# A change to a kernel

A Trainium2 kernel in Tile. Each change is traced through the code before it is run; then its result is given, and at the end why.

## The inputs

From the reference program:

~~~python
D_MODEL = 1024
BATCH = 1
SEQ = 512
DEPTH = 1
GRID_W = 64
CTX_LEN = 256
N_MIXERS = 2
N_A_LAYERS = (DEPTH + N_MIXERS - 1) // N_MIXERS
N_B_LAYERS = DEPTH // N_MIXERS
POOL_WINDOWS = (2, 4, 8, 16)
POOL_GROUPS = 4
POOL_GROUP_DIM = D_MODEL // POOL_GROUPS
NA_HEADS = 16
NA_HEAD_DIM = D_MODEL // NA_HEADS
WIN_H = 8
WIN_W = 16
COL_BAND = 2 * WIN_W
D_FF = 2816
CONV_W = 3
ADA_CHUNKS = 6
EPS = 1e-6
NEG_INF = -1e30
DEPTH_2 = 2
CHUNK = 64
Q_BLOCK = 128
N_HEADS = 16
HEAD_DIM = 64
D_ATT = N_HEADS * HEAD_DIM
SSM_GROUP = 16
D_SSM = D_MODEL
N_GROUPS = D_SSM // SSM_GROUP
STATE = 64
_FF_RAW = -(-8 * D_MODEL // 3)
D_FF_2 = -(-_FF_RAW // 256) * 256
N_FOX = (DEPTH_2 + 1) // 2
N_S5 = DEPTH_2 // 2
DT_MIN = 1e-3
DT_MAX = 1e-1
_drawn_inputs = setup_inputs
def setup_inputs(seed=0):
    out = dict(first_inputs(seed))
    for name, value in second_inputs(seed + 1).items():
        if name != "x":
            out[name + "_2"] = value
    return out
def setup_inputs(seed=0):
    import zlib
    import numpy as np
    out = dict(_drawn_inputs(seed))
    spreads = {}
    factors = {'ffn_conv_b': 3.846,
     'fox_q_gain_2': 4.061,
     'fox_k_gain_2': 4.102,
     's5_lam_re_2': 200.0,
     'mix_post_gain_2': 2.757,
     'ffn_post_gain_2': 3.717,
     's5_log_dt_2': 37.28,
     's5_lam_im_2': 34.456,
     's5_b_re_2': 48.048,
     's5_b_im_2': 48.224,
     's5_c_re_2': 48.864,
     's5_c_im_2': 48.12}
    for name, (base, spread) in spreads.items():
        noise = np.random.default_rng([zlib.crc32(name.encode()), seed]).standard_normal(out[name].shape)
        drawn = base * np.exp(spread * noise) if base else spread * noise
        out[name] = jnp.asarray(drawn.astype(out[name].dtype))
    for name, factor in factors.items():
        out[name] = (out[name] * factor).astype(out[name].dtype)
    return out
~~~

## The kernel

This version passes the check below. Parts that the changes do not touch are left out, as marked.

~~~python
from contextlib import ExitStack
import numpy as np
import concourse.bass as bass
import concourse.tile as tile
from concourse import mybir
from concourse._compat import with_exitstack
F32 = mybir.dt.float32
F32R = mybir.dt.float32r
I32 = mybir.dt.int32
AF = mybir.ActivationFunctionType
ALU = mybir.AluOpType
PSUM = bass.MemoryType.PSUM
S = 512
D = 1024
KD = 8
# ... lines 16 to 18 left out
NW = 8
RAW = 3
NSLOT = 51
HALF = 256
# ... lines 23 to 31 left out
class Weights:
    def __init__(self, k, units):
        self.k, self.units = k, units
        self.nd = self.np = self.ng = self.freed = 0
        self.raw, self.ready = [], []
        self.limit = len(units)
    def dma(self):
        while self.nd < min(len(self.units), self.limit) and self.nd - self.np < RAW:
            ap = self.units[self.nd]
            t = self.k.wp.tile([128, 1024], F32, name="raw", tag="raw", bufs=RAW)
            t = t[:, :ap.shape[1]]
            self.k.nc.sync.dma_start(t, ap)
            self.raw.append(t)
            self.nd += 1
    def prep(self):
# ... lines 47 to 50 left out
        hi = self.k.wp.tile([128, 1024], F32R, name="whi", tag="whi", bufs=NW)[:, :n]
        lo = self.k.wp.tile([128, 1024], F32R, name="wlo", tag="wlo", bufs=NW)[:, :n]
        nc.scalar.activation(hi, t, AF.Copy)
        nc.vector.tensor_tensor(lo, t, hi.bitcast(F32), op=ALU.subtract)
# ... lines 55 to 57 left out
    def fill(self):
        while self.np < min(len(self.units), self.limit, self.freed + NW):
            self.prep()
    def get(self):
        assert self.ready, "weights not ready"
        self.ng += 1
        return self.ready.pop(0)
# ... lines 65 to 68 left out
class Kern:
    def __init__(self, ctx, tc, a):
        self.tc, self.nc, self.a, self.ctx = tc, tc.nc, a, ctx
        nc = self.nc
        self.cp = ctx.enter_context(tc.tile_pool(name="cp", bufs=1))
        self.wp = ctx.enter_context(tc.tile_pool(name="wp", bufs=1))
        self.xp = ctx.enter_context(tc.tile_pool(name="xp", bufs=1))
        self.pp = ctx.enter_context(tc.tile_pool(name="pp", bufs=8, space=PSUM))
        self.sp = None
        self.dram = ctx.enter_context(tc.tile_pool(name="dr", bufs=1, space=bass.MemoryType.DRAM))
        self.bg = []
    def ps(self, name="ps"):
        return self.pp.tile([128, 512], F32, name=name, tag="ps", bufs=8)
    def s(self, name="s", dt=F32):
        return self.sp.tile([128, 512], dt, name=name, tag="s")
    def small(self, shape, name, dt=F32, bufs=2):
        return self.cp.tile(shape, dt, name=name, tag=name, bufs=bufs)
    def col(self, name, i):
        if name == "g2p":
            return self.g2p[:, i:i + 1]
        o, w = _COLS[name]
        assert i < w
        return self.cols[:, o + i:o + i + 1]
    def cslice(self, name):
        o, w = _COLS[name]
        return self.cols[:, o:o + w]
# ... lines 95 to 99 left out
    def split(self, src, hi, lo):
        self.nc.scalar.activation(hi, src, AF.Copy)
        self.nc.vector.tensor_tensor(lo, src, hi.bitcast(F32), op=ALU.subtract)
    def consts(self):
# ... lines 104 to 108 left out
        self.ones = self.cp.tile([128, 2], F32, name="ones")
# ... lines 110 to 116 left out
    def sums(self, ps, ssq, tts):
        for t in tts:
            self.nc.tensor.matmul(ps[:, t:t + 1], ssq[:, t * 128:(t + 1) * 128], self.ones[:, 0:1],
                                  start=True, stop=True)
    def rsqrt(self, src, n, out, mean, eps):
# ... lines 122 to 126 left out
        ts, tt, stt = nc.vector.tensor_scalar, nc.vector.tensor_tensor, nc.vector.scalar_tensor_tensor
# ... lines 128 to 148 left out
    def boundary(self, fin, post, pre, nxt):
# ... lines 150 to 153 left out
        ssq = self.s("ssq")
        H = (slice(0, HALF), slice(HALF, S))
        def evac(m, h, ps):
            c = slice(0, S) if h is None else H[h]
            pc = slice(0, S) if h is None else slice(0, HALF)
# ... lines 159 to 171 left out
        last = list(range(KD - sk, KD))
# ... lines 173 to 177 left out
        sps = self.ps("sums")
        bps = self.ps("bc")
# ... lines 180 to 200 left out
        ssq2 = self.s("ssq2")
        if nxt is not None:
            nxt.begin()
            uh = [self.s("uh", F32R) for _ in range(KD)]
            ul = [self.s("ul", F32R) for _ in range(KD)]
# ... lines 206 to 274 left out
    def rs_bc(self, rs):
# ... lines 276 to 278 left out
        self.nc.scalar.activation(t, p, AF.Copy)
        return t
class FFN:
# ... lines 282 to 285 left out
    def begin(self):
        k = self.k
        self.gu = [k.w.get() for _ in range(4)]
        self.gp = [k.ps("grp") for _ in range(4)]
    def group(self, kk, h):
        c = slice(0, S) if h is None else (slice(0, HALF), slice(HALF, S))[h]
        uh, ul = self.u
        for (wh, wl), p in zip(self.gu, self.gp):
            w = slice(kk * 128, (kk + 1) * 128)
            self.k.mm3(p[:, c], wh[:, w], wl[:, w], uh[kk][:, c], ul[kk][:, c], kk == 0, kk == KD - 1)
    def up(self, wu, p):
        uh, ul = self.u
        for kk in range(KD):
            w = slice(kk * 128, (kk + 1) * 128)
            self.k.mm3(p, wu[0][:, w], wu[1][:, w], uh[kk], ul[kk], kk == 0, kk == KD - 1)
    def evac(self, m, pg, pv, quick):
        k, nc = self.k, self.k.nc
        h = k.s("h")
        if self.conv:
            acc = []
            for j, p in ((0, pg), (22, pv)):
                t = k.s("cv")
                nc.scalar.activation(t, p, AF.Identity, bias=k.col("conv_b", j + m),
                                     scale=k.col("conv_w", 44 + j + m))
                nc.vector.scalar_tensor_tensor(t[:, 1:S], p[:, 0:S - 1], k.col("conv_w", j + m), t[:, 1:S],
                                               op0=ALU.mult, op1=ALU.add)
                nc.vector.scalar_tensor_tensor(t[:, 0:S - 1], p[:, 1:S], k.col("conv_w", 88 + j + m),
                                               t[:, 0:S - 1], op0=ALU.mult, op1=ALU.add)
                acc.append(t)
            g = k.s("gl")
            nc.scalar.activation(g, acc[0], AF.Gelu_apprx_tanh)
            v = acc[1]
        else:
# ... lines 319 to 321 left out
            nc.scalar.activation(g, t, AF.Silu)
# ... lines 323 to 326 left out
        k.split(h, hh, hl)
        self.h.append((hh, hl))
    def dthunk(self, w, p, j, c, n):
        def f():
            hh, hl = self.h[j]
            ws = slice(j * 128, (j + 1) * 128)
            self.k.mm3(p, w[0][:, ws], w[1][:, ws], hh[:, c], hl[:, c], j == 0, j == n - 1)
        return f
    def run(self):
# ... lines 336 to 338 left out
        for part, n in enumerate(PARTS):
# ... lines 340 to 346 left out
            for i, m in enumerate(ms):
                pg, pv = k.ps("pg"), k.ps("pv")
                self.up(k.w.get(), pg)
                self.up(k.w.get(), pv)
                if part == 0 and i == 0 and not self.conv:
                    self.rsb = k.rs_bc(self.rs)
                pend.append((m, pg, pv))
# ... lines 354 to 360 left out
            y = [k.s("yp") for _ in range(KD)] if part == 0 else self.y
            def yev(mm, p):
                if part == 0:
                    nc.scalar.activation(y[mm], p, AF.Copy)
# ... lines 365 to 367 left out
            w0, w1 = k.w.get(), k.w.get()
            p0, p1 = k.ps("py"), k.ps("py")
            c = slice(0, S)
# ... lines 371 to 376 left out
            for mm in range(2, KD):
                w = k.w.get()
                p = k.ps("py")
                for j in range(n):
                    self.dthunk(w, p, j, c, n)()
                yev(mm, p)
            self.y = y
        self.skew = 4
        self.fw = {}
    def thunks(self, m, h, p):
        k = self.k
        if m not in self.fw:
            self.fw[m] = k.w.get()
        n = PARTS[-1]
        c = slice(0, S) if h is None else (slice(0, HALF), slice(HALF, S))[h]
        pc = slice(0, S) if h is None else slice(0, HALF)
        return [self.dthunk(self.fw[m], p[:, pc], j, c, n) for j in range(n)]
    def retire(self, m):
        if m < KD - self.skew:
            self.k.w.retire(1)
        elif m == KD - 1:
            self.k.w.retire(self.skew)
    def fin(self):
        return Fin(self)
class Fin:
    def __init__(self, f):
        self.f, self.skew, self.y = f, f.skew, f.y
    def psum(self, m):
        return self.f.k.ps()
    def thunks(self, m, h, p):
        return self.f.thunks(m, h, p)
    def retire(self, m):
        self.f.retire(m)
    def evac(self, y, c, ps, pc):
        self.f.k.nc.vector.tensor_tensor(y[:, c], y[:, c], ps[:, pc], op=ALU.add)
# ... lines 412 to 656 stand in the diff
        self.skew, self.y = 4, None
        self.w, self.p, self.done = {}, {}, {}
    def psum(self, m):
        if m not in self.p:
            self.p[m] = self.k.ps("po")
        return self.p[m]
    def mv(self, t, h):
        if not self.perm:
            return t if h is None else t[:, h * HALF:(h + 1) * HALF]
        if h is None:
            return t
        return t.rearrange("p (t j) -> p t j", t=8)[:, :, h * 32:(h + 1) * 32]
    def thunks(self, m, h, p, n=KD):
        if m not in self.w:
            self.w[m] = self.k.w.get()
        wh, wl = self.w[m]
        out = p if h is None else p[:, 0:HALF]
        def f(kk):
            ws = slice(kk * 128, (kk + 1) * 128)
            zh, zl = self.z[kk]
            self.k.mm3(out, wh[:, ws], wl[:, ws], self.mv(zh, h), self.mv(zl, h), kk == 0, kk == KD - 1)
        n0 = self.done.get(m, 0) if h is None else 0
        r = [lambda kk=kk: f(kk) for kk in range(n0, n)]
        if h is None:
            self.done[m] = n
        return r
    def retire(self, m):
        if m < KD - self.skew:
            self.k.w.retire(1)
        elif m == KD - 1:
            self.k.w.retire(self.skew)
    def evac(self, y, c, ps, pc):
        if self.perm:
            nj = (pc.stop - pc.start) // 8
            o = y[:, c].rearrange("p (j t) -> p j t", t=8)
            i = ps[:, pc].rearrange("p (t j) -> p j t", j=nj)
            self.k.nc.scalar.activation(o, i, AF.Copy)
        else:
            self.k.nc.scalar.activation(y[:, c], ps[:, pc], AF.Copy)
class Fox:
# ... lines 697 to 699 left out
    def begin(self):
        k = self.k
        self.gu = [k.w.get() for _ in range(4)]
        self.gp = [k.ps("grp") for _ in range(4)]
    def group(self, kk, h):
        uh, ul = self.u
        mm = self.k.nc.tensor.matmul
        for t in ((0, 1), (2, 3))[h] if h is not None else range(4):
            tc = slice(t * 128, (t + 1) * 128)
            for c in range(2):
                wh, wl = self.gu[2 * c + kk // 4]
                ws = slice((kk % 4) * 256, (kk % 4 + 1) * 256)
                out = self.gp[t][:, c * 256:(c + 1) * 256]
                first, last = kk == 0, kk == KD - 1
                mm(out, uh[kk][:, tc], wh[:, ws], start=first and c == 0, stop=False, skip_group_check=True)
                mm(out, uh[kk][:, tc], wl[:, ws], start=False, stop=False, skip_group_check=True)
                mm(out, ul[kk][:, tc], wh[:, ws], start=False, stop=last, skip_group_check=True)
# ... lines 717 to 722 left out
    def tok(self, us, t, out, n=256):
        uh, ul = self.u
        tc = slice(t * 128, (t + 1) * 128)
        for kk in range(KD):
            rh, rl = self.wslice(us, kk, n)
            self.k.mm3(out, uh[kk][:, tc], ul[kk][:, tc], rh, rl, kk == 0, kk == KD - 1)
    def chunk(self, nu, ev, n=256):
        st = {}
        def f(t):
            k = self.k
            if t == 0:
                st["u"] = [k.w.get() for _ in range(nu)]
            if n > 256:
                p = k.ps("pc")
                self.tok(st["u"], t, p[:, 0:n], n)
                ev(t, p)
            else:
                if t % 2 == 0:
                    st["p"] = k.ps("pc")
# ... lines 742 to 749 left out
    def qk_ev(self, pr):
        k, nc = self.k, self.k.nc
        def ev(t, p):
            if t == 0:
                self.qr[pr] = [k.s("qr") for _ in range(2)]
            o = self.qr[pr][t // 2][:, (t % 2) * 256:(t % 2 + 1) * 256]
            nc.scalar.activation(o, p, AF.Copy, scale=self.rs[:, t:t + 1])
# ... lines 757 to 759 left out
    def qk_norm(self, pr):
        k, nc = self.k, self.k.nc
        ss = k.small([128, 16], "qss", bufs=2)
        r = k.small([128, 16], "qrn", bufs=2)
# ... lines 764 to 771 left out
        for i in range(2):
            v = qr[i].rearrange("p (a d) -> p a d", d=64)
            nc.vector.tensor_tensor(v, v, r[:, 8 * i:8 * i + 8, None].to_broadcast([128, 8, 64]), op=ALU.mult)
    def qk_tr(self, pr):
        k, nc = self.k, self.k.nc
        qr = self.qr.pop(pr)
        out = []
        for j in range(2):
# ... lines 780 to 783 left out
            hi, lo = k.s("qkh", F32R), k.s("qkl", F32R)
            g = (self.qg8 if j == 0 else k.col("kg", 0))
            nc.scalar.activation(hi, p, AF.Copy, scale=g)
            nc.vector.scalar_tensor_tensor(lo, p, g, hi.bitcast(F32), op0=ALU.mult, op1=ALU.subtract)
            out += [hi, lo]
# ... lines 789 to 810 left out
        nc.scalar.activation(e, e, AF.Exp, scale=-1.0)
        nc.scalar.activation(l, e, AF.Ln, bias=k.ones[0:16, 0:1])
        nc.vector.tensor_tensor(z, z, l, op=ALU.subtract)
        on = k.s("fo")[0:16, :]
        nc.gpsimd.memset(on, 1.0)
        c = k.s("fc")[0:16, :]
        nc.vector.tensor_tensor_scan(c, on, z, 0.0, op0=ALU.mult, op1=ALU.add)
        nc.scalar.activation(e, c, AF.Copy, scale=-1.0)
# ... lines 819 to 825 left out
    SEG = ((0, 0, 128), (0, 128, 384), (1, 0, 384), (2, 0, 512))
# ... lines 827 to 840 left out
        self.bias[h] = b3
    def sc(self, h):
# ... lines 843 to 859 left out
        bias = self.bias.pop(h)
        for b in range(4):
# ... lines 862 to 864 left out
            nc.vector.tensor_tensor_reduce(out=s3[i][:, c0:c1], in0=p3[i][:, o:o + n], in1=bias[i][:, c0:c1],
                                           op0=ALU.add, op1=ALU.max, scale=1.0, scalar=-3.0e38,
                                           accum_out=mx[:, b:b + 1])
            nc.vector.tensor_scalar(nm[:, b:b + 1], mx[:, b:b + 1], -1.0, None, op0=ALU.mult)
            nc.scalar.activation(s3[i][:, c0:c1], s3[i][:, c0:c1], AF.Exp, bias=nm[:, b:b + 1],
                                 accum_out=rsum[:, b:b + 1])
# ... lines 871 to 876 left out
    def tr(self, h):
        k, nc = self.k, self.k.nc
        s3 = self.p.pop(h)
        ps = [k.ps("ptr") for _ in range(3)]
        pt = [k.s("pT") for _ in range(3)]
        for j in range(4):
            i, o = ((0, 0), (1, 0), (2, 0), (1, 384))[j]
            for b in range(j, 4):
                si, c0, _ = self.SEG[b]
# ... lines 886 to 929 left out
    def og_tr(self, g):
        k, nc = self.k, self.k.nc
        og = self.og.pop(g)
        for f in range(2):
# ... lines 934 to 937 left out
            hi, lo = k.s("ogh", F32R), k.s("ogl", F32R)
# ... lines 939 to 942 left out
        self.qr, self.qkT, self.v, self.ck, self.bias = {}, {}, {}, {}, {}
# ... lines 944 to 1014 left out
class S5Prep:
# ... lines 1016 to 1022 left out
        self.first = [self.init0, self.init1, self.init2]
        self.todo = [lambda i=i: self.piece(i) for i in range(18)]
        self.st, self.bc = {}, {}
# ... lines 1026 to 1079 left out
        nc.scalar.activation(sn, sn, AF.Sin, scale=-1.0, bias=self.hpi)
# ... lines 1081 to 1087 left out
    def init2(self):
        k, nc = self.k, self.k.nc
        tt = nc.vector.tensor_tensor
# ... lines 1091 to 1095 left out
        tt(t[1], lre, lre, op=ALU.mult)
        tt(t[2], lim, lim, op=ALU.mult)
        tt(t[1], t[1], t[2], op=ALU.add)
        nc.vector.reciprocal(t[1], t[1])
        tt(t[2], nre, lre, op=ALU.mult)
        tt(t[3], aim, lim, op=ALU.mult)
        tt(t[2], t[2], t[3], op=ALU.add)
        tt(self.zr, t[2], t[1], op=ALU.mult)
        tt(t[2], aim, lre, op=ALU.mult)
        tt(t[3], nre, lim, op=ALU.mult)
        tt(t[2], t[2], t[3], op=ALU.subtract)
        tt(self.zi, t[2], t[1], op=ALU.mult)
    def elem(self, i):
# ... lines 1109 to 1115 left out
        ar, ai = wc[:, 0:256], wc[:, 256:512]
        bc = self.bc.pop(i)
# ... lines 1118 to 1141 left out
        g(q(ar), bb(br), n8(0), op=ALU.mult)
        g(q(t4), bb(bi), n8(1), op=ALU.mult)
        g(ar, ar, t4, op=ALU.subtract)
# ... lines 1145 to 1155 left out
    def mats(self, i):
# ... lines 1157 to 1162 left out
        for h in range(2):
            hr = slice(64 * h, 64 * h + 64)
            for ri, c in ((0, cr), (1, ci)):
                src = c[hr].rearrange("p (r x) -> p r x", r=2)[:, :, 16:144]
# ... lines 1167 to 1175 left out
        ks = k.s("s5ks")[0:16, :].rearrange("p (r h x) -> p r h x", r=2, h=2)
# ... lines 1177 to 1184 left out
        ks = ks.rearrange("p r h x -> p (r h) x")
# ... lines 1186 to 1191 left out
class S5:
# ... lines 1193 to 1232 left out
    def sv(self, m):
# ... lines 1234 to 1247 left out
        tt, gt = nc.vector.tensor_tensor, nc.gpsimd.tensor_tensor
        ar, ai, br, bi = a[:, 0:256], a[:, 256:512], b[:, 0:256], b[:, 256:512]
        tt(ar, vr, c, op=ALU.mult)
        tt(br, vi, s, op=ALU.mult)
        tt(ai, vi, c, op=ALU.mult)
        tt(bi, vr, s, op=ALU.mult)
        tt(ar, ar, br, op=ALU.add)
        tt(ai, ai, bi, op=ALU.subtract)
        nc.vector.tensor_tensor_scan(br, d0, ar, 0.0, op0=ALU.mult, op1=ALU.add)
# ... lines 1257 to 1263 left out
        gt(ar, br, c, op=ALU.mult)
        gt(ai, br, s, op=ALU.mult)
        tt(w1, bi, s, op=ALU.mult)
        tt(w2, bi, c, op=ALU.mult)
# ... lines 1268 to 1294 left out
    def gelu(self, m):
# ... lines 1296 to 1298 left out
        hi, lo = k.s("yh", F32R), k.s("yl", F32R)
# ... lines 1300 to 1303 left out
        for kk in ks:
# ... lines 1305 to 1307 left out
    def glu_ev(self, m, p):
# ... lines 1309 to 1312 left out
        nc.scalar.activation(t, p, AF.Tanh, scale=0.5)
        nc.vector.scalar_tensor_tensor(t, t, 1.0, y, op0=ALU.add, op1=ALU.mult)
        hi, lo = k.s("zh", F32R), k.s("zl", F32R)
        nc.scalar.activation(hi, t, AF.Copy, scale=0.5)
        nc.vector.scalar_tensor_tensor(lo, t, 0.5, hi.bitcast(F32), op0=ALU.mult, op1=ALU.subtract)
# ... lines 1318 to 1384 left out
def ffn_units(up, down):
    u = []
    m = 0
    for p, n in enumerate(PARTS):
        for _ in range(n):
            u += [up[m, 0], up[m, 1]]
            m += 1
        for yy in range(KD):
            u.append(down[p][yy])
    return u
def prestart(k, nxt, pre):
    nc = k.nc
    nxt.begin()
    uh = [k.s("uh", F32R) for _ in range(KD)]
    ul = [k.s("ul", F32R) for _ in range(KD)]
    nxt.u = (uh, ul)
    ssq = k.s("ssq2")
    for i in range(KD):
        g = k.col(*pre(i))
        nc.scalar.activation(uh[i], k.x[i], AF.Copy, scale=g)
        nc.vector.scalar_tensor_tensor(ul[i], k.x[i], g, uh[i].bitcast(F32), op0=ALU.mult, op1=ALU.subtract)
        if i == 0:
            nc.scalar.activation(ssq, k.x[i], AF.Square)
        else:
            q = k.s("sq")
            nc.scalar.activation(q, k.x[i], AF.Square)
            nc.gpsimd.tensor_tensor(ssq, ssq, q, op=ALU.add)
        nxt.group(i, None)
    sp2 = k.ps("sums2")
    k.sums(sp2, ssq, (0, 1, 2, 3))
    nxt.rs = k.small([128, 4], "rs")
# ... lines 1416 to 1418 left out
def body(ctx, tc, a, phases):
    k = Kern(ctx, tc, a)
    units = []
    for ph in phases:
        if ph == "p1":
            units += [a["pool"][i] for i in range(2)]
            units += ffn_units(a["f1_up"], [a["f1_d%d" % p] for p in range(len(PARTS))])
        if ph == "m0":
            units += list_units(a["fox_qk"], 8, 2)[:4] + [a["fox_v0"][:, :816], a["fox_v0"][:, 816:1632],
                                                           a["fox_v0"][:, 1632:]]
            for kind, i in (("q", 2), ("q", 3), ("v", 1), ("q", 4), ("q", 5), ("g", 0), ("v", 2), ("q", 6),
# ... lines 1430 to 1432 left out
                units += [t[i][:, 0:1024], t[i][:, 1024:2048]]
            units += [a["fox_out"][m] for m in range(8)]
        if ph == "m1":
            for nm in ("s5_win", "s5_glu", "s5_wout"):
                units += [a[nm][m] for m in range(8)]
        if ph in ("w0", "w1"):
            i = int(ph[1])
            units += ffn_units(a["sw_up"][i], [a["sw_d%d" % p][i] for p in range(len(PARTS))])
    k.w = Weights(k, units)
    with tc.manual_schedule():
        k.consts()
        k.load_x()
        k.sp = ctx.enter_context(tc.tile_pool(name="sp", bufs=NSLOT))
        if "m1" in phases:
            k.prep = S5Prep(k)
            if "w0" not in phases:
                for f in k.prep.first + k.prep.todo:
                    f()
            elif "p1" not in phases:
                k.bg += k.prep.first
        objs = [make(k, ph) for ph in phases]
        if phases[0] == "p1":
            Start(k).run(objs[0])
            if "m1" in phases:
                k.bg += k.prep.first
        else:
            k.w.fill()
            prestart(k, objs[0], objs[0].pre)
        for o, nx, ph in zip(objs, objs[1:] + [None], phases):
            if ph == "w0" and "m1" in phases:
                k.bg += k.prep.todo
            o.run()
            while k.bg:
                k.step()
            k.boundary(o.fin(), o.post, nx and nx.pre, nx)
def list_units(t, n, parts):
    r = []
    for i in range(n):
        w = t[i].shape[1] // parts
        r += [t[i][:, j * w:(j + 1) * w] for j in range(parts)]
    return r
def make(k, ph):
    i = int(ph[1])
    if ph == "p1":
        o = FFN(k, True)
        o.post = lambda j: ("g2p", j)
# ... lines 1479 to 1485 left out
def cols_array(ins):
    v = np.zeros((128, NCOLS), np.float32)
    def put(name, arr, off=0):
        o, w = _COLS[name]
        arr = np.asarray(arr).reshape(-1, 128).T
        v[:, o + off:o + off + arr.shape[1]] = arr
    put("c", ins["c"])
    put("ada_b", ins["ada_b"])
    for n, s in (("mix_pre", "mix_pre_g"), ("mix_post", "mix_post_g"), ("ffn_pre", "ffn_pre_g"),
                 ("ffn_post", "ffn_post_g"), ("pool_scale", "pool_scale"), ("conv_w", "ffn_conv_w"),
                 ("conv_b", "ffn_conv_b"), ("pre2", "mix_pre_gain_2"), ("post2", "mix_post_gain_2"),
                 ("fpre2", "ffn_pre_gain_2"), ("fpost2", "ffn_post_gain_2")):
        put(n, ins[s])
    put("qg", np.concatenate([np.asarray(ins["fox_q_gain_2"]).ravel()] * 2))
    put("kg", np.concatenate([np.asarray(ins["fox_k_gain_2"]).ravel()] * 2))
    return v
def up_units(g, u):
    r = [np.asarray(w).reshape(8, 128, 22, 128).transpose(2, 1, 0, 3).reshape(22, 128, 1024) for w in (g, u)]
    return np.ascontiguousarray(np.stack(r, 1))
def down_units(w):
    out = []
    h0 = 0
    for n in PARTS:
        b = np.asarray(w)[h0 * 128:(h0 + n) * 128].reshape(n, 128, 8, 128).transpose(2, 1, 0, 3)
        out.append(np.ascontiguousarray(b.reshape(8, 128, n * 128)))
        h0 += n
    return out
def ssm_order():
    return np.arange(128).reshape(8, 16).T.ravel()
def tok_units(w):
    w = np.asarray(w)
    return w.reshape(8, 128, w.shape[1]).transpose(1, 0, 2).reshape(128, -1)
def sq_units(w):
# ... lines 1519 to 1525 stand in the diff
    e = np.zeros((4, 16), np.float32)
# ... lines 1527 to 1533 stand in the diff
        f["f1_d%d" % p] = d
    w = np.asarray(ins["fox_w_in_2"])[0]
    f["fox_qk"] = np.stack([tok_units(np.concatenate([w[:, i * 128:(i + 1) * 128],
                                                      w[:, 1024 + i * 128:1024 + (i + 1) * 128]], 1)) for i in range(8)])
    f["fox_v0"] = tok_units(np.concatenate([w[:, 2048:2304], w[:, 4096:4112]], 1))
    f["fox_v"] = np.stack([tok_units(w[:, 2048 + i * 256:2048 + (i + 1) * 256]) for i in range(1, 4)])
    f["fox_g"] = np.stack([tok_units(w[:, 3072 + i * 256:3072 + (i + 1) * 256]) for i in range(4)])
    f["fox_out"] = sq_units(np.asarray(ins["fox_w_out_2"])[0])
    i8 = lambda n: np.asarray(ins[n])[0]
    cpt = lambda v: v.reshape(32, 2, 64).transpose(1, 2, 0).reshape(128, 32)
    f["s5_par"] = np.ascontiguousarray(np.concatenate(
        [cpt(i8("s5_lam_re_2")), cpt(i8("s5_lam_im_2")),
         cpt(np.broadcast_to(i8("s5_log_dt_2")[:, None], (64, 64)))], 1))
    b4 = [i8(n).reshape(32, 2, 64, 16).transpose(1, 2, 0, 3).reshape(128, 32, 16) for n in ("s5_b_re_2", "s5_b_im_2")]
    c4 = [i8(n).transpose(0, 2, 1).reshape(32, 2, 64, 16).transpose(1, 2, 0, 3).reshape(128, 32, 16)
          for n in ("s5_c_re_2", "s5_c_im_2")]
    f["s5_bc"] = np.ascontiguousarray(np.stack(b4 + c4, 1).reshape(128, 4, 16, 32).transpose(2, 0, 1, 3).reshape(16, 128, 128))
    f["s5_d"] = np.ascontiguousarray(i8("s5_d_2").reshape(64, 16).T)
    row = np.concatenate([np.arange(1, 65), np.arange(9), [0.0], np.ones(63)]).astype(np.float32)
    f["s5_cst"] = np.ascontiguousarray(np.broadcast_to(row, (128, 137)))
    for n, w in (("s5_win", "s5_w_in_2"), ("s5_glu", "s5_w_glu_2"), ("s5_wout", "s5_w_out_2")):
        o = (np.arange(8)[:, None] * 128 + ssm_order()[None]).ravel()
        m = i8(w)
        if n != "s5_wout":
            m = m[:, o]
        if n != "s5_win":
            m = m[o]
        f[n] = sq_units(m)
    f["bf"] = np.ascontiguousarray(np.asarray(ins["fox_b_f_2"]).reshape(16, 1))
    f["x"] = np.ascontiguousarray(np.asarray(ins["x"])[0].T.reshape(8, 128, 512).transpose(1, 0, 2))
    f["cols"] = cols_array(ins)
    f["ident"] = np.eye(128, dtype=np.float32)
    f["sw_up"] = np.stack([up_units(ins["ffn_w_gate_2"][i], ins["ffn_w_up_2"][i]) for i in range(2)])
    d = [down_units(ins["ffn_w_down_2"][i]) for i in range(2)]
# ... lines 1568 to 1570 left out
def kernel(**inputs):
# ... lines 1572 to 1584 left out
    return np.ascontiguousarray(y.transpose(1, 0, 2).reshape(1024, 512).T)[None]
~~~

## The check

Each version is built for the chip and then run in the instruction-level simulator with its race detector on. The run must end, and the outputs must be finite and agree with the reference within bounds. A version can fail by a data race, a semaphore race, a deadlock, NaN or inf, wrong values, a read of memory that it has not written, or a refusal by the build. The simulator fills memory that was never written with NaN and refuses most reads of bytes that still belong to an earlier tile. Tile gives a tile its slot at its first write; tiles of one tag take their slots in the order in which the code first writes them, while other ready work may be reordered; a deadlock over slots is found when the kernel is built. The race detector takes semaphore waits and drains, with what follows from them, as order. Queue order serves between TensorE's matmuls and transposes, except in the row-tile case below; on another engine it does not order a compute instruction's write after an earlier compute instruction's read, whatever the distance. It also counts as data races, when nothing orders them, two engines on one PSUM bank and 32-partition quadrant, reads included; two matmuls from different row tiles of one tiling mode into one bank and quadrant; and two Pool instructions in which different Q7 cores both read or both write the same 16 partitions, the cores being counted from each operand's start partition. A wait on an engine's compute instruction covers its earlier compute instructions. Most reads of SBUF or PSUM bytes last written under another tensor's name are refused, padding included.

## Change 1, to the kernel above

~~~diff
--- before.py
+++ after.py
@@ -412,245 +412,284 @@
 class Start:
     def __init__(self, k):
         self.k = k
-    def more(self, n):
+    def issue(self, n):
         k = self.k
-        for j, kk in self.queue[:n]:
-            t = [k.s("ada") for _ in range(2)]
-            for i in range(2):
-                k.nc.sync.dma_start(t[i], k.a["ada"][j, kk][:, i * 512:(i + 1) * 512])
-            self.pc[j, kk] = t
+        for j, i, pe in self.queue[:n]:
+            if pe:
+                t = k.wp.tile([128, 1024], F32, name="adap", tag="raw", bufs=RAW)
+            else:
+                t = k.wp.tile([128, 1024], F32, name="adad", tag="whi" if j == 2 else "wlo", bufs=NW)
+            k.nc.sync.dma_start(t, k.a["ada_p" if pe else "ada_d"][j, i])
+            self.pc[j, i, pe] = t
         self.queue = self.queue[n:]
-    def ada_dve(self, j, kk, first):
+    def dots(self, t, col):
+        for i in range(2):
+            self.k.nc.vector.tensor_tensor_reduce(out=t[i], in0=t[i], in1=self.csb[i], op0=ALU.mult, op1=ALU.add,
+                                                  scale=1.0, scalar=0.0, accum_out=self.dc[:, i, col:col + 1])
+    def dve(self, j, i):
+        t = self.pc.pop((j, i, False))
+        self.dots([t[:, 0:512], t[:, 512:1024]], j * 8 + 4 + i)
+    def pe(self, j, i):
+        k, nc = self.k, self.k.nc
+        if i == 0:
+            self.row[j] = k.ps("ar")
+        t = self.pc.pop((j, i, True))
+        for h in range(2):
+            kk = 2 * i + h
+            nc.tensor.matmul(self.row[j][0:1, :], self.cs[:, kk:kk + 1], t[:, h * 512:(h + 1) * 512],
+                             start=kk == 0, stop=kk == 7)
+        if i == 3:
+            r = k.s("arow")
+            nc.scalar.activation(r[0:1, :], self.row.pop(j)[0:1, :], AF.Copy)
+            self.arow[j] = r
+    def pcols(self, j):
+        k, nc = self.k, self.k.nc
+        p = k.ps("ac")
+        r = self.arow.pop(j)
+        for i in range(4):
+            nc.tensor.matmul(p[:, i:i + 1], r[0:1, i * 128:(i + 1) * 128], k.ones[0:1, 0:1], start=True, stop=True)
+        c = slice(j * 8, j * 8 + 4)
+        nc.vector.tensor_tensor(self.mods[:, c], p[:, 0:4], k.cslice("ada_b")[:, c], op=ALU.add)
+    def dcols(self, j, n):
         nc = self.k.nc
-        t = self.pc[j, kk]
-        if first:
-            self.acc[j] = [self.k.s("acc") for _ in range(2)]
-        for a, w in zip(self.acc[j], t):
-            if first:
-                nc.vector.tensor_scalar(a, w, self.cs[:, kk:kk + 1], None, op0=ALU.mult)
-            else:
-                nc.vector.scalar_tensor_tensor(a, w, self.cs[:, kk:kk + 1], a, op0=ALU.mult, op1=ALU.add)
-        self.more(1)
-    def ada_pe(self, j, ks):
-        k, nc = self.k, self.k.nc
-        p = [k.ps("ar") for _ in range(2)]
-        for kk in ks:
-            for i in range(2):
-                nc.tensor.matmul(p[i][0:1, :], self.cs[:, kk:kk + 1], self.pc[j, kk][i],
-                                 start=kk == ks[0], stop=kk == ks[-1])
-            self.more(1)
-        r = [k.s("arow") for _ in range(2)]
-        for i in range(2):
-            nc.scalar.activation(r[i][0:1, :], p[i][0:1, :], AF.Copy)
-        self.row[j] = r
-    def ada_cols(self, j, last=None):
-        k, nc = self.k, self.k.nc
-        p = k.ps("ac")
-        srcs = []
-        if j in self.acc:
-            srcs.append((self.acc.pop(j), 128, self.k.ones[:, 0:1]))
-        if j in self.row:
-            srcs.append((self.row.pop(j), 1, self.k.ones[0:1, 0:1]))
-        if last is not None:
-            srcs.append((self.pc[j, last], 128, self.cs[:, last:last + 1]))
-        for n, (t, kr, o) in enumerate(srcs):
-            for i in range(8):
-                nc.tensor.matmul(p[:, i:i + 1], t[i // 4][0:kr, i % 4 * 128:(i % 4 + 1) * 128], o, start=(n == 0 and i == 0),
-                                 stop=n == len(srcs) - 1, skip_group_check=True)
-        nc.vector.tensor_tensor(self.mods[:, j * 8:(j + 1) * 8], p[:, 0:8], k.cslice("ada_b")[:, j * 8:(j + 1) * 8],
-                                op=ALU.add)
+        c = slice(j * 8 + 8 - n, j * 8 + 8)
+        nc.vector.tensor_tensor(self.mods[:, c], self.dc[:, 0, c], self.dc[:, 1, c], op=ALU.add)
+        nc.vector.tensor_tensor(self.mods[:, c], self.mods[:, c], self.k.cslice("ada_b")[:, c], op=ALU.add)
     def mod(self, j):
         return self.mods[:, j * 8:(j + 1) * 8]
-    def sumsq(self, tiles, adds):
-        k, nc = self.k, self.k.nc
-        ssq = k.s("ssq")
-        nc.scalar.activation(ssq, tiles[0], AF.Square)
-        for t in tiles[1:]:
-            q = k.s("sq")
-            nc.scalar.activation(q, t, AF.Square)
-            adds(ssq, ssq, q, op=ALU.add)
-        return ssq
-    def norm(self, ssq):
-        k = self.k
+    def norm(self, parts):
+        k, nc = self.k, self.k.nc
         sp = k.ps("sums")
-        k.sums(sp, ssq, range(4))
+        for t in range(4):
+            for i, q in enumerate(parts):
+                nc.tensor.matmul(sp[:, t:t + 1], q[:, t * 128:(t + 1) * 128], k.ones[:, 0:1],
+                                 start=i == 0, stop=i == len(parts) - 1)
         r = k.small([128, 4], "rs")
         for g in k.rsqrt(sp[:, 0:4], 4, r, 1.0 / D, EPS):
             g()
         p = k.ps("bc")
         k.bcast(p, r, range(4))
         return p
-    def mix(self, i):
+    def square(self, i, src):
+        k, nc = self.k, self.k.nc
+        q = k.s("sq")
+        nc.scalar.activation(q, src, AF.Square)
+        if i in (0, 1, 7):
+            self.sq.append(q)
+        elif i % 2 == 0:
+            nc.gpsimd.tensor_tensor(self.sq[0], self.sq[0], q, op=ALU.add)
+        else:
+            nc.vector.tensor_tensor(self.sq[1], self.sq[1], q, op=ALU.add)
+    def window(self, i, eng):
         k, nc = self.k, self.k.nc
         g = i // 2
         w = 2 << g
-        tt = nc.gpsimd.tensor_tensor if i in (4, 6) else nc.vector.tensor_tensor
-        u = self.u[i]
-        sc = k.wp.tile([128, 1024], F32, name="win", tag="whi", bufs=NW)
-        a = sc[:, 0:512 + 16]
-        b = k.wp.tile([128, 1024], F32, name="win2", tag="whi", bufs=NW)[:, 0:528] if w > 2 else None
-        lo, hi = 1, 527
-        if w > 2:
+        tt = eng.tensor_tensor
+        u = self.xr[i]
+        out = k.s("win")
+        e = w // 2
+        ec = self.edge[:, 16 * g:16 * g + 16]
+        if w == 2:
+            tt(out[:, 1:512], u[:, 0:511], u[:, 1:512], op=ALU.add)
+            tt(out[:, 0:1], u[:, 0:1], ec[:, 0:1], op=ALU.mult)
+        else:
+            a = k.wp.tile([128, 1024], F32, name="win", tag="whi", bufs=NW)[:, 0:528]
+            b = k.wp.tile([128, 1024], F32, name="win2", tag="whi", bufs=NW)[:, 0:528] if w > 4 else None
+            lo, hi = 1, 527
             nc.gpsimd.memset(a[:, 0:8], 0.0)
             nc.gpsimd.memset(a[:, 521:528], 0.0)
-        tt(a[:, 9:520], u[:, 0:511], u[:, 1:512], op=ALU.add)
-        nc.gpsimd.tensor_copy(a[:, 8:9], u[:, 0:1])
-        if w > 2:
+            nc.gpsimd.tensor_copy(a[:, 8:9], u[:, 0:1])
             nc.gpsimd.tensor_copy(a[:, 520:521], u[:, 511:512])
-        d = 1
-        while 2 * d < w:
-            lo, hi = lo + d, hi - d
-            tt(b[:, lo:hi], a[:, lo - d:hi - d], a[:, lo + d:hi + d], op=ALU.add)
-            a, b = b, a
-            d *= 2
-        e = w // 2
-        ec = self.edge[:, 16 * g:16 * g + 16]
-        nc.vector.tensor_tensor(a[:, 8:8 + e], a[:, 8:8 + e], ec[:, 0:e], op=ALU.mult)
-        nc.vector.tensor_tensor(a[:, 520 - e:520], a[:, 520 - e:520], ec[:, 16 - e:16], op=ALU.mult)
-        z = k.s("z")
-        nc.vector.scalar_tensor_tensor(z, a[:, 8:520], 1.0 / w, u, op0=ALU.mult, op1=ALU.subtract)
-        hi_, lo_ = k.s("zh", F32R), k.s("zl", F32R)
-        k.split(z, hi_, lo_)
-        self.z[i] = (hi_, lo_)
+            tt(a[:, 9:520], u[:, 0:511], u[:, 1:512], op=ALU.add)
+            d = 1
+            while 4 * d < w:
+                lo, hi = lo + d, hi - d
+                tt(b[:, lo:hi], a[:, lo - d:hi - d], a[:, lo + d:hi + d], op=ALU.add)
+                a, b = b, a
+                d *= 2
+            tt(out, a[:, 8 - d:520 - d], a[:, 8 + d:520 + d], op=ALU.add)
+            tt(out[:, 0:e], out[:, 0:e], ec[:, 0:e], op=ALU.mult)
+            tt(out[:, 512 - e:512], out[:, 512 - e:512], ec[:, 16 - e:16], op=ALU.mult)
+        self.win[i] = out
     def run(self, nxt):
         k, nc = self.k, self.k.nc
-        self.pc, self.acc, self.row, self.z = {}, {}, {}, {}
+        self.pc, self.row, self.arow, self.win = {}, {}, {}, {}
         self.mods = k.cp.tile([128, 48], F32, name="mods")
+        self.dc = k.cp.tile([128, 2, 48], F32, name="dc")
         self.cs = k.cp.tile([128, 8], F32, name="cs")
-        self.edge = k.cp.tile([128, 64], F32, name="edge")
+        self.edge = k.cp.tile([128, 72], F32, name="edge")
+        self.csb = [k.s("csb") for _ in range(2)]
+        for i in range(2):
+            nc.sync.dma_start(self.csb[i], k.a["c_row"][0:1, i * 512:(i + 1) * 512].to_broadcast([128, 512]))
         nc.sync.dma_start(self.edge, k.a["edge"])
+        order = (1, 0, 2, 4, 3)
+        self.queue = [(j, i, pe) for j in order for i in range(4) for pe in (True, False)]
+        x = k.x
+        self.issue(6)
         nc.scalar.activation(self.cs, k.cslice("c"), AF.Silu)
-        order = (1, 0, 2, 4, 3)
-        self.queue = [(j, kk) for j in order for kk in range(8)]
-        self.more(7)
+        self.sq = []
+        for i in range(KD):
+            self.square(i, x[i])
+            if i == 5:
+                for h in range(2):
+                    nc.scalar.activation(self.csb[h], self.csb[h], AF.Silu)
+        def pe(j, i):
+            self.pe(j, i)
+            self.issue(2)
+        pe(1, 0)
+        bc = self.norm(self.sq)
+        bcs = k.s("bcs")
+        nc.scalar.activation(bcs, bc, AF.Copy)
+        pe(1, 1)
+        xr = self.xr = [k.s("xr") for i in range(KD)]
+        for i in (6, 4):
+            nc.gpsimd.tensor_tensor(xr[i], x[i], bcs, op=ALU.mult)
+            self.window(i, nc.gpsimd)
+        for i in (0, 1):
+            nc.vector.tensor_tensor(xr[i], x[i], bc, op=ALU.mult)
+            self.dve(1, i)
+        for i in (0, 1):
+            self.window(i, nc.vector)
+        pe(1, 2)
+        pe(1, 3)
+        for i in (2, 3, 5, 7):
+            nc.vector.tensor_tensor(xr[i], x[i], bc, op=ALU.mult)
+        self.dve(1, 2)
+        self.dve(1, 3)
+        pe(0, 0)
+        self.pcols(1)
+        self.dcols(1, 4)
+        for i in (2, 3):
+            self.window(i, nc.vector)
+        self.pe(0, 1)
+        k.w.limit = 1
+        k.w.dma()
+        self.dve(0, 0)
+        self.window(5, nc.vector)
+        self.pe(0, 2)
         k.w.limit = 2
         k.w.dma()
-        x = k.x
-        ssq = self.sumsq(x, nc.vector.tensor_tensor)
-        bc = self.norm(ssq)
-        xr = []
-        for i in range(KD):
-            t = k.s("xr")
-            nc.vector.tensor_tensor(t, x[i], bc, op=ALU.mult)
-            xr.append(t)
-        self.u = xr
-        for j in order[:2]:
-            for kk in range(5):
-                self.ada_dve(j, kk, kk == 0)
-            self.ada_pe(j, (5, 6, 7))
-            self.ada_cols(j)
+        self.dve(0, 1)
+        self.window(7, nc.vector)
+        self.dve(0, 2)
+        pe(0, 3)
         gm = k.small([128, 8], "gm", bufs=1)
+        ngm = k.small([128, 8], "ngm", bufs=1)
+        nsh = k.small([128, 8], "nsh", bufs=1)
         nc.vector.scalar_tensor_tensor(gm, self.mod(1), 1.0, k.cslice("mix_pre"), op0=ALU.add, op1=ALU.mult)
-        for i in (6, 4, 0, 1, 2, 3, 5, 7):
-            nc.scalar.activation(xr[i], xr[i], AF.Identity, scale=gm[:, i:i + 1],
-                                 bias=self.mods[:, i:i + 1])
+        nc.vector.tensor_scalar(ngm, gm, -1.0, None, op0=ALU.mult)
+        nc.vector.tensor_tensor(gm, gm, self.edge[:, 64:72], op=ALU.mult)
+        self.dve(0, 3)
+        self.pcols(0)
+        self.dcols(0, 4)
+        sh = self.mod(0)
+        nc.vector.tensor_scalar(nsh, sh, -1.0, None, op0=ALU.mult)
         k.w.fill()
         wu = [k.w.get(), k.w.get()]
+        self.issue(4)
+        pe(2, 0)
+        pe(2, 1)
         y = [None] * KD
-        ssq = k.s("ssq")
-        firsty = [True]
+        z = [None] * KD
+        self.sq = []
         def pool_mm(g):
             wh, wl = wu[g // 2]
             for mt in range(2):
                 p = k.ps("pp")
                 for kt in range(2):
                     o = (g % 2) * 512 + kt * 256 + mt * 128
-                    zh, zl = self.z[2 * g + kt]
+                    zh, zl = z[2 * g + kt]
                     k.mm3(p, wh[:, o:o + 128], wl[:, o:o + 128], zh, zl, kt == 0, kt == 1)
                 i = 2 * g + mt
                 y[i] = k.s("y")
-                nc.scalar.activation(y[i], p, AF.Copy, scale=k.col("pool_scale", i))
-                if firsty[0]:
-                    nc.scalar.activation(ssq, y[i], AF.Square)
-                    firsty[0] = False
+                if mt:
+                    nc.vector.tensor_scalar(y[i], p, k.col("pool_scale", i), None, op0=ALU.mult)
                 else:
-                    q = k.s("sq")
-                    nc.scalar.activation(q, y[i], AF.Square)
-                    nc.gpsimd.tensor_tensor(ssq, ssq, q, op=ALU.add)
-        self.mix(6)
-        self.mix(4)
-        self.mix(0)
-        self.mix(1)
-        pool_mm(0)
-        self.ada_pe(2, range(8))
-        self.mix(2)
-        self.mix(3)
-        pool_mm(1)
-        self.mix(5)
-        pool_mm(2)
-        self.mix(7)
-        pool_mm(3)
+                    nc.scalar.activation(y[i], p, AF.Copy, scale=k.col("pool_scale", i))
+                self.square(i, y[i])
+        def z1(i):
+            nc.scalar.activation(self.win[i], self.win[i], AF.Identity, scale=gm[:, i:i + 1], bias=sh[:, i:i + 1])
+            nc.vector.scalar_tensor_tensor(xr[i], xr[i], ngm[:, i:i + 1], self.win[i], op0=ALU.mult, op1=ALU.add)
+        def z2(i):
+            b = nsh[:, i:i + 1]
+            h, l = k.s("zh", F32R), k.s("zl", F32R)
+            nc.scalar.activation(h, xr[i], AF.Identity, bias=b)
+            nc.vector.scalar_tensor_tensor(l, xr[i], b, h.bitcast(F32), op0=ALU.add, op1=ALU.subtract)
+            z[i] = h, l
+        for i in range(KD + 1):
+            if i < KD:
+                z1(i)
+            if i:
+                z2(i - 1)
+            if i and i % 2 == 0:
+                pool_mm(i // 2 - 1)
+            if i in (2, 4):
+                pe(2, 2 + (i - 2) // 2)
+            if i == 6:
+                self.dve(2, 0)
+                self.dve(2, 1)
         k.w.retire(2)
-        self.ada_cols(2)
-        for kk in range(5):
-            self.ada_dve(4, kk, kk == 0)
-        bc = self.norm(ssq)
+        self.dve(2, 2)
+        self.dve(2, 3)
+        self.pcols(2)
+        self.dcols(2, 4)
         gp = k.small([128, 8], "gp", bufs=1)
         nc.vector.tensor_tensor(gp, self.mod(2), k.cslice("mix_post"), op=ALU.mult)
-        ssq2 = k.s("ssq2")
+        bc = self.norm(self.sq)
+        for i in range(4):
+            pe(4, i)
+        self.pcols(4)
+        for i in range(4):
+            self.dve(4, i)
+        self.dcols(4, 4)
+        gm2 = k.small([128, 8], "gm2", bufs=1)
+        nc.vector.scalar_tensor_tensor(gm2, self.mod(4), 1.0, k.cslice("ffn_pre"), op0=ALU.add, op1=ALU.mult)
+        self.sq = []
         for i in range(KD):
             t = k.s("xt")
             nc.vector.scalar_tensor_tensor(t, y[i], gp[:, i:i + 1], bc, op0=ALU.mult, op1=ALU.mult)
-            nc.vector.tensor_tensor(x[i], x[i], t, op=ALU.add)
-            if i == 0:
-                nc.scalar.activation(ssq2, x[i], AF.Square)
-            else:
-                q = k.s("sq")
-                nc.scalar.activation(q, x[i], AF.Square)
-                nc.gpsimd.tensor_tensor(ssq2, ssq2, q, op=ALU.add)
-        self.ada_pe(4, (5, 6, 7))
-        self.ada_cols(4)
-        bc = self.norm(ssq2)
-        xr = []
-        for i in range(KD):
-            t = k.s("xr")
-            nc.vector.tensor_tensor(t, x[i], bc, op=ALU.mult)
-            xr.append(t)
-        gm2 = k.small([128, 8], "gm2", bufs=1)
-        nc.vector.scalar_tensor_tensor(gm2, self.mod(4), 1.0, k.cslice("ffn_pre"), op0=ALU.add, op1=ALU.mult)
-        for kk in range(4):
-            self.ada_dve(3, kk, kk == 0)
-        self.ada_pe(3, (4, 5, 6))
-        k.w.limit = len(k.w.units)
+            (nc.gpsimd if i % 2 else nc.vector).tensor_tensor(x[i], x[i], t, op=ALU.add)
+            self.square(i, x[i])
+        for i in range(4):
+            pe(3, i)
+        k.w.limit = 6
         k.w.fill()
-        self.ada_cols(3, 7)
+        for i in range(4):
+            self.dve(3, i)
+        bc = self.norm(self.sq)
+        self.pcols(3)
+        self.dcols(3, 4)
+        sh2 = self.mod(3)
         nxt.begin()
         uh = [k.s("uh", F32R) for _ in range(KD)]
         ul = [k.s("ul", F32R) for _ in range(KD)]
         nxt.u = (uh, ul)
+        def u1(i):
+            nc.vector.scalar_tensor_tensor(xr[i], x[i], gm2[:, i:i + 1], bc, op0=ALU.mult, op1=ALU.mult)
+        u1(0)
         for i in range(KD):
-            u = xr[i]
-            nc.scalar.activation(u, xr[i], AF.Identity, scale=gm2[:, i:i + 1], bias=self.mod(3)[:, i:i + 1])
-            k.split(u, uh[i], ul[i])
+            b = sh2[:, i:i + 1]
+            nc.scalar.activation(uh[i], xr[i], AF.Identity, bias=b)
+            if i + 1 < KD:
+                u1(i + 1)
+            nc.vector.scalar_tensor_tensor(ul[i], xr[i], b, uh[i].bitcast(F32), op0=ALU.add, op1=ALU.subtract)
             nxt.group(i, None)
-        self.a5 = None
-        k.bg += [lambda kk=kk: self.late(kk) for kk in range(10)]
+            if i == 3:
+                k.w.limit = len(k.w.units)
+                k.w.fill()
+        k.bg += [lambda kk=kk: self.late(kk) for kk in range(9)]
         k.g2p = k.cp.tile([128, 8], F32, name="g2p")
     def late(self, n):
         k, nc = self.k, self.k.nc
-        if n == 0:
-            self.a5 = [k.s("acc5") for _ in range(2)]
-        if n == 9:
-            return self.late_cols()
         if n:
-            kk = n - 1
-            for t, a in zip(self.pc.pop((5, kk)), self.a5):
-                if kk == 0:
-                    nc.vector.tensor_scalar(a, t, self.cs[:, kk:kk + 1], None, op0=ALU.mult)
-                else:
-                    nc.vector.scalar_tensor_tensor(a, t, self.cs[:, kk:kk + 1], a, op0=ALU.mult, op1=ALU.add)
+            self.dots(self.pc.pop(n - 1), 40 + n - 1)
         if n < 8:
-            self.pc[5, n] = [k.s("ada5") for _ in range(2)]
+            self.pc[n] = [k.s("ada5") for _ in range(2)]
             for i in range(2):
-                nc.sync.dma_start(self.pc[5, n][i], k.a["ada"][5, n][:, i * 512:(i + 1) * 512])
-    def late_cols(self):
-        k, nc = self.k, self.k.nc
-        p = k.ps("ac")
-        for i in range(8):
-            nc.tensor.matmul(p[:, i:i + 1], self.a5[i // 4][:, (i % 4) * 128:(i % 4 + 1) * 128], k.ones[:, 0:1],
-                             start=True, stop=True)
-        nc.vector.tensor_tensor(self.mod(5), p[:, 0:8], k.cslice("ada_b")[:, 40:48], op=ALU.add)
-        nc.vector.tensor_tensor(k.g2p, self.mod(5), k.cslice("ffn_post"), op=ALU.mult)
+                nc.sync.dma_start(self.pc[n][i], k.a["ada_l"][n][:, i * 512:(i + 1) * 512])
+        if n == 8:
+            self.dcols(5, 8)
+            nc.vector.tensor_tensor(k.g2p, self.mod(5), k.cslice("ffn_post"), op=ALU.mult)
 class OutProj:
     def __init__(self, k, z, perm):
         self.k, self.z, self.perm = k, z, perm
@@ -1519,7 +1558,12 @@
     return np.ascontiguousarray(np.asarray(w).reshape(8, 128, 8, 128).transpose(2, 1, 0, 3).reshape(8, 128, 1024))
 def host_arrays(ins):
     f = {}
-    f["ada"] = np.ascontiguousarray(np.asarray(ins["ada_w"])[0].reshape(8, 128, 6, 1024).transpose(2, 0, 1, 3))
+    w = np.asarray(ins["ada_w"])[0].reshape(1024, 6, 1024)[:, :5]
+    f["ada_p"] = np.ascontiguousarray(w[:, :, :512].reshape(4, 2, 128, 5, 512).transpose(3, 0, 2, 1, 4)
+                                      .reshape(5, 4, 128, 1024))
+    f["ada_d"] = np.ascontiguousarray(w[:, :, 512:].transpose(1, 2, 0).reshape(5, 4, 128, 1024))
+    f["ada_l"] = np.ascontiguousarray(np.asarray(ins["ada_w"])[0][:, 5120:].T.reshape(8, 128, 1024))
+    f["c_row"] = np.ascontiguousarray(np.asarray(ins["c"]).reshape(1, 1024))
     f["pool"] = np.ascontiguousarray(np.asarray(ins["pool_w"])[0].reshape(2, 2, 2, 128, 256)
                                      .transpose(0, 3, 1, 2, 4).reshape(2, 128, 1024))
     t = np.arange(S)
@@ -1527,7 +1571,8 @@
     for g, w in enumerate((2, 4, 8, 16)):
         r = w / (np.minimum(t + w // 2, S) - np.maximum(t - w // 2, 0)).astype(np.float32)
         e[g, :8], e[g, 8:] = r[:8], r[-8:]
-    f["edge"] = np.ascontiguousarray(np.broadcast_to(e.reshape(1, 64), (128, 64)))
+    e = np.concatenate([e.ravel(), np.repeat(1.0 / np.array([2, 4, 8, 16], np.float32), 2)]).reshape(1, 72)
+    f["edge"] = np.ascontiguousarray(np.broadcast_to(e, (128, 72)))
     w = np.asarray(ins["ffn_w_up"])[0]
     f["f1_up"] = up_units(w[:, :FF], w[:, FF:])
     for p, d in enumerate(down_units(np.asarray(ins["ffn_w_down"])[0])):
~~~

### Trace

1. Hunks in order.
- `more` becomes `issue`: modulation weights land in tags `raw` (3 slots), `wlo` (8) and, for j=2, `whi` (8), no longer in `sp`.
- `dots`/`dve`: multiply-reduce on Vector into the new `dc` [128,2,48]. `pe`: a row in one PSUM bank. `pcols`/`dcols`: fill columns of `mods`.
- `norm`: sums several partial squares per column. `square`: three partial tiles.
- `window`: works on the unscaled `xr`, and its last addition goes to an `sp` tile.
- `run`: new order, `csb`, `ngm`, `nsh`, wider `edge`, `z1`/`z2`, limits 1, 2, 6, all.
- `late`: 9 pieces using `dots`.
- Host: `ada_p`, `ada_d`, `ada_l`, `c_row`, `edge` with 72 columns.

2. Host layout for `pe`. `ada_p` is reshaped (4,2,128,5,512) and transposed to (j, a, p, h, c). Half h of unit i holds rows (2i+h)*128+p, and `kk = 2 * i + h` selects `cs[:, kk]`, which holds Silu of c[kk*128+p]. Columns 0..511 are covered. `start=kk == 0, stop=kk == 7` gives one group of eight in a bank that nothing else uses, so groups started in other banks do not clear its bits.

3. Layout for `dve`. `ada_d` has output columns 512+128i+p on partition p and all 1024 inputs along the row. Destination `j * 8 + 4 + i` matches `dcols(j, 4)`, slice j*8+4..j*8+8. `ada_l` chunk n goes to column 40+n, and `dcols(5, 8)` reads 40..47. `late(8)` runs `dots` for chunk 7 before `dcols`. Each read `dc` element has both halves written by `for i in range(2)`.

4. Is the multiply-reduce legal? `out=t[i], in0=t[i], in1=self.csb[i]`: all fp32 in SBUF, partition 0, exact in-place overlap; the accumulator is [128,1] fp32. The same call form occurs in `sc`. `csb` is DMAed for both halves and given Silu at `i == 5`, before the first `dve(1, 0)`.

5. `raw` slots. `issue(6)` places (1,0),(1,1),(1,2). `pe(1,0)` frees one, then (1,3) enters; next (0,0), (0,1), (0,2), and after `pe(0,0)` (0,3). `self.pe(0, 1)` issues nothing, and unit 0 takes its slot with limit 1. `self.pe(0, 2)` makes room for unit 1. `pe(0, 3)` makes room for (2,0). `fill` consumes units 0 and 1 before `issue(4)` adds (2,1),(2,2): three live. From there each `pe` frees one before adding one.

6. Queue total: 6 + 12 (six local `pe` calls on j=1,0) = 18, +4 = 22, +8 = 30, +8 = 38, `pe(3,0)` makes 40. That equals 5*4*2. Every `pop` finds its key: (3,3) is issued by `pe(3,0)`, ahead of its use.

7. `wlo` slots. Before `dve(1,0)` there are five: (1,0)..(1,3),(0,0). By `pe(0,0)` ten have been issued less four consumed. (4,0) to (4,2) join two unit tiles: 5. After the pool matmuls the units' tiles are free; `pe(4,0..3)` adds (4,3),(3,0),(3,1),(3,2), giving 7. `dve(4,*)` frees 4, and (3,3) makes 4 live. `k.w.limit = 6` then prepares units 2..5: 4+4 = 8, exactly `NW`. Without the limit there would be more, with `dve(3, i)` behind them. The limit closes it.

8. `whi` slots. Window scratch: 6 and 4 take two each, 2 and 3 one each, 5 and 7 two each; each is last read inside its own window, so ten uses recycle over eight. Then (2,0..3) plus two units make 6. Later 4 units, then `if i == 3` fills to 10 units: 4 in `gu` plus 4 ready is 8. `nxt.begin()` needs four ready units and finds units 2..5. The body of `prep` is left out, but the fill starts from nd=np=2 with no raw tile, as it did before the change.

9. `sp` slots. Near the loop: `csb` 2, `xr` 8, `win` 8, `y` 8, at most 4 `z`, 3 partial squares and a few temporaries: below 51. At the end: `csb` 2, `xr` 8, `uh`/`ul` 16, squares 3. During FFN `csb` replaces the former `acc5` pair, and `ada5` stays. One background piece fewer moves the later preparation a step earlier; that code is mostly left out.

10. Window bounds. For w=16: a is valid on 0..528, then 2..526 (d=1), then 4..524 (d=2). The final d=4 reads `a[:, 4:516]` and `a[:, 12:524]`, inside. For w=8: d=2 reads 6:518 and 10:522, inside 2..526. For w=4: 7:519 and 9:521, initialised by the pair sums, both copies and memsets. For w=2, out[0] is u[0] times the edge factor 2, and the right edge factor is 1, so its omission is harmless.

11. Is the shift lost? The old z is window(gm*x+sh)*r/w minus (gm*x+sh). The normalised window of a constant is that constant, so z is gm*(W/w - x). New: `z1` forms gm*W/w + sh - gm*x, and `z2` adds `nsh`. The result is equal. `ngm` is computed before `gm` is multiplied by `edge[:, 64:72]`, which repeats 1/w twice per group. `mod(0)` is complete before `nsh`.

12. PSUM. `norm` closes each column's three-part group before the next `start`, so clearing bits harms nothing. The Trainium skill's PSUM page says that clearing leaves data intact. `pcols` uses separate columns and closed groups, all K=1. `bc` is read by Scalar and Vector; the dependencies on one tensor's bank serialise them. GpSimd reads `bcs`, the SBUF copy, so the no-PSUM rule holds.

13. Engine races. `square` adds even indices on GpSimd into sq[0] and odd on Vector into sq[1]; separate tiles, with generated waits. x[i] updated on GpSimd is then read by Scalar under tracked dependencies. All Pool operands in the changed code start at partition 0, so there the same core owns the same partitions. Reusing `xr[i]` in `u1` follows `z2`'s reads of the same tile.

14. Space. `cp` grows by `dc` 384 B, `edge` 32, `ngm` 32, `nsh` 32: 480 B per partition. The large pools are 19*4096 + 51*2048 + x 16384 = 198656 of about 212992 B. The remaining `cp` tiles are partly unseen, so the total cannot be formed; the growth is small.

15. Weighing: no printed line shows a failure. The riskiest new access is the weight data in `wlo`, full at eight slots before `dve(3, i)`; `k.w.limit = 6` closes it. What remains is the unseen `cp` total and background slots. The forecast is a pass.

Verdict before the run: it passes the check (chance of passing: 83 in 100).

### Result

The version passed the check.

## Why change 1 passed

A near version deadlocked:

~~~text
DeadlockException: Deadlock detected!
Tile raw_393 (needed by I-394, InstDMACopy from kernel.py::43) is waiting for a slot of tag 'raw' (without tag= or offset=, a tile's tag is its name) of pool 'wp' (bufs=3); all of that tag's slots are held by adap_351, adap_375, adap_381.
If the tiles on a line above must be live at the same time, raise bufs= for their tag or give some of them another tag.
  line 1621, in kernel: with tile.TileContext(nc) as tc:
~~~

From that version to this one:

~~~diff
--- before.py
+++ after.py
@@ -419,5 +419,5 @@
                 t = k.wp.tile([128, 1024], F32, name="adap", tag="raw", bufs=RAW)
             else:
-                t = k.wp.tile([128, 1024], F32, name="adad", tag="wlo", bufs=NW)
+                t = k.wp.tile([128, 1024], F32, name="adad", tag="whi" if j == 2 else "wlo", bufs=NW)
             k.nc.sync.dma_start(t, k.a["ada_p" if pe else "ada_d"][j, i])
             self.pc[j, i, pe] = t
@@ -562,8 +562,12 @@
         for i in (2, 3):
             self.window(i, nc.vector)
-        pe(0, 1)
+        self.pe(0, 1)
+        k.w.limit = 1
+        k.w.dma()
         self.dve(0, 0)
         self.window(5, nc.vector)
-        pe(0, 2)
+        self.pe(0, 2)
+        k.w.limit = 2
+        k.w.dma()
         self.dve(0, 1)
         self.window(7, nc.vector)
@@ -581,8 +585,9 @@
         sh = self.mod(0)
         nc.vector.tensor_scalar(nsh, sh, -1.0, None, op0=ALU.mult)
+        k.w.fill()
+        wu = [k.w.get(), k.w.get()]
+        self.issue(4)
         pe(2, 0)
         pe(2, 1)
-        k.w.limit = 2
-        wu = []
         y = [None] * KD
         z = [None] * KD
@@ -617,7 +622,4 @@
             if i:
                 z2(i - 1)
-            if i == 1:
-                k.w.fill()
-                wu = [k.w.get(), k.w.get()]
             if i and i % 2 == 0:
                 pool_mm(i // 2 - 1)
@@ -651,5 +653,5 @@
         for i in range(4):
             pe(3, i)
-        k.w.limit = len(k.w.units)
+        k.w.limit = 6
         k.w.fill()
         for i in range(4):
@@ -673,4 +675,7 @@
             nc.vector.scalar_tensor_tensor(ul[i], xr[i], b, uh[i].bitcast(F32), op0=ALU.add, op1=ALU.subtract)
             nxt.group(i, None)
+            if i == 3:
+                k.w.limit = len(k.w.units)
+                k.w.fill()
         k.bg += [lambda kk=kk: self.late(kk) for kk in range(9)]
         k.g2p = k.cp.tile([128, 8], F32, name="g2p")
~~~

The tightest place is tag `raw`, three slots shared by the `adap` pieces and the pool weight units. After `self.pe(0, 1)` frees one slot, no `issue` follows. `k.w.limit = 1` and `k.w.dma()` put unit 0 there. `self.pe(0, 2)` with limit 2 does the same for unit 1. `k.w.fill()` then prepares both before `self.issue(4)` adds (2,1) and (2,2) beside (2,0).

The near version called `pe(0, 1)` and `pe(0, 2)`, each with `issue(2)`, and first fetched units at `i == 1`. By then 13 PE pieces had been issued and 10 used. The three left were (2,2), (2,3) and (4,0), likely the printed `adap_351`, `adap_375` and `adap_381`. The message says `raw_393` waits for a slot that they hold. Piece (2,2) is released by `pe(2, 2)`, which is written after `pool_mm(0)`. That matmul needs the weights from the waiting DMA, so the cycle is closed.

The rule comes from the message, the stated check and the code: slots of one tag go in written order, a tile needs a released slot, and `tc.manual_schedule()` keeps TensorE's instructions in written order, so `pe(2, 2)` cannot pass `pool_mm(0)`. The build stopped there, so no program of the near version reached a chip. The simulator pass settles nothing about the chip.

The trace in hindsight. Step 5 decided it: its raw sequence recounts correctly and covers the place where the near version locked.

Step 7 is false in "ten have been issued less four consumed". By `pe(0, 0)` three Vector pieces came from `issue(6)` and five from five `pe` calls, so eight were issued and four were live. Its later counts 5, 7, 4 and 8 hold.

Step 15 ranks `wlo` with `k.w.limit = 6` as riskiest. No printed run isolates that line (not run); the printed failure is on `raw`.

Steps 8 and 9 leaned on left-out lines for `prep` and the background work, and step 14 on unseen `cp` tiles. The pass settles those doubts for build and simulator.

To carry over. When prefetched pieces share a slot tag with weights, count the live tiles at each fetch in written order, and where they hold all of the tag's slots, check that at least one holder's last reader does not stand behind a consumer of the tile being fetched.
